# A change to a kernel

A Trainium2 kernel in raw Bass. Each change is traced through the code before it is run; then its result is given, and at the end why.

## The inputs

From the reference program:

~~~python
D_MODEL = 1024
BATCH = 1
SEQ = 1024
DEPTH = 1
DEC_BATCH = 8
DEC_SEQ = 1
PAST_LEN = 4096
PAGE_SIZE = 128
H_A = 4
DK_A = 32
DV_A = 2 * DK_A
W_A = H_A * DV_A
Q_BLOCK = 128
D_LRU = D_MODEL // 2
N_LRU_BLOCKS = 8
LRU_BLOCK = D_LRU // N_LRU_BLOCKS
CONV_W = 4
LRU_C = 8.0
H_C = 4
DH_C = 64
W_C = H_C * DH_C
DIL_PATTERNS = ((128, 1), (512, 4), (2048, 16))
MAX_WINDOW = 2048
D_MIX = W_A + D_LRU + W_C
SPLIT_SIZES = (W_A, W_A, W_A, W_A, D_LRU, D_LRU, W_C, W_C, W_C, W_C)
D_IN = sum(SPLIT_SIZES)
RMS_EPS = 1e-6
kernel_name = "hymba_diffattn_rglru_dilated_step"
_drawn_inputs = setup_inputs
def setup_inputs(seed: int = 0) -> dict:
    key = jax.random.key(seed)
    ks = jax.random.split(key, 26)
    n_pages = PAST_LEN // PAGE_SIZE
    n_used = DEC_BATCH * n_pages
    n_pool = n_used + max(1, n_used // 4)
    w_buf = min(MAX_WINDOW, PAST_LEN)
    page_table = jax.random.permutation(ks[0], n_pool)[:n_used].reshape(DEC_BATCH, n_pages).astype(jnp.int32)
    u = jax.random.uniform(ks[1], (DEPTH, D_LRU), jnp.float32, 0.9, 0.999)
    a0 = u ** (1.0 / LRU_C)
    lru_lambda = jnp.log(a0) - jnp.log1p(-a0)
    return {
        "x_prompt": _normal(ks[2], (BATCH, SEQ, D_MODEL)),
        "x_sample": _normal(ks[3], (DEC_BATCH, DEC_SEQ, D_MODEL)),
        "cache_a_k": _normal(ks[4], (DEPTH, n_pool, PAGE_SIZE, H_A, 2 * DK_A)),
        "cache_a_v": _normal(ks[5], (DEPTH, n_pool, PAGE_SIZE, H_A, DV_A)),
        "state_conv": _normal(ks[6], (DEPTH, DEC_BATCH, CONV_W - 1, D_LRU)),
        "state_lru": _normal(ks[7], (DEPTH, DEC_BATCH, D_LRU), 0.5),
        "cache_c_k": _normal(ks[8], (DEPTH, DEC_BATCH, w_buf, H_C, DH_C)),
        "cache_c_v": _normal(ks[9], (DEPTH, DEC_BATCH, w_buf, H_C, DH_C)),
        "page_table": page_table,
        "ln_pre": 1.0 + _normal(ks[10], (DEPTH, D_MODEL), 0.05),
        "ln_post": 1.0 + _normal(ks[11], (DEPTH, D_MODEL), 0.05),
        "w_in": _normal(ks[12], (DEPTH, D_MODEL, D_IN), D_MODEL ** -0.5),
        "w_out": _normal(ks[13], (DEPTH, D_MIX, D_MODEL), D_MIX ** -0.5),
        "lam_q1": _normal(ks[14], (DEPTH, DK_A), 0.1),
        "lam_k1": _normal(ks[15], (DEPTH, DK_A), 0.1),
        "lam_q2": _normal(ks[16], (DEPTH, DK_A), 0.1),
        "lam_k2": _normal(ks[17], (DEPTH, DK_A), 0.1),
        "subln_g": 1.0 + _normal(ks[18], (DEPTH, DV_A), 0.05),
        "conv_w": _normal(ks[19], (DEPTH, CONV_W, D_LRU), CONV_W ** -0.5),
        "conv_b": _normal(ks[20], (DEPTH, D_LRU), 0.01),
        "w_rgate": _normal(ks[21], (DEPTH, N_LRU_BLOCKS, LRU_BLOCK, LRU_BLOCK), LRU_BLOCK ** -0.5),
        "b_rgate": _normal(ks[22], (DEPTH, D_LRU), 0.01),
        "w_igate": _normal(ks[23], (DEPTH, N_LRU_BLOCKS, LRU_BLOCK, LRU_BLOCK), LRU_BLOCK ** -0.5),
        "b_igate": _normal(ks[24], (DEPTH, D_LRU), 0.01),
        "lru_lambda": lru_lambda,
    }
def setup_inputs(seed=0):
    import zlib
    import numpy as np
    out = dict(_drawn_inputs(seed))
    spreads = {}
    factors = {'lam_q1': 3.442,
     'lam_k1': 8.0,
     'lam_q2': 8.0,
     'lam_k2': 5.517,
     'b_rgate': 22.058,
     'b_igate': 8.0}
    for name, (base, spread) in spreads.items():
        noise = np.random.default_rng([zlib.crc32(name.encode()), seed]).standard_normal(out[name].shape)
        drawn = base * np.exp(spread * noise) if base else spread * noise
        out[name] = __import__('jax').numpy.asarray(drawn.astype(out[name].dtype))
    for name, factor in factors.items():
        out[name] = (out[name] * factor).astype(out[name].dtype)
    return out
~~~

## The kernel

This version passes the check below. Parts that the changes do not touch are left out, as marked.

~~~python
from contextlib import ExitStack
import concourse.bass as bass
from concourse import mybir
P = 128
S = 1024
NB = 8
SW = S + NB
D = 1024
KT = D // P
HA, DKA = 4, 32
HC, DHC = 4, 64
HCA = 2 * HA
W_BR = 256
DL = 512
PAGES, PAGE = 32, 128
QPP = P // PAGES
PPP = PAGE // QPP
CH = 4
NCH = PPP // CH
NK = NB * NCH
SCALE_A, SCALE_C = DKA ** -0.5, DHC ** -0.5
# ... lines 22 to 24 left out
CW = SW // 3
# ... lines 26 to 28 left out
ACT = mybir.ActivationFunctionType
# ... lines 30 to 36 stand in the diff
TI = {n: t for t, n in enumerate(NAMES)}
KEPT = ["qa0", "qa1", "qc0", "qc1", "ka0", "ka1", "kc0", "kc1", "xb0", "xb1", "xb2", "xb3"]
PASSING = [n for n in NAMES if n not in KEPT]
GATES = [n for n in NAMES if n[0] == "g"]
# ... lines 41 to 56 left out
K_AT = {k_step(n): n for n in range(NK)}
# ... lines 58 to 84 stand in the diff
TURNS = [j for j in JOBS if j[1] == "turn"]
assert len(JOB_AT) == len(JOBS)
# ... lines 87 to 93 stand in the diff
YS_AT = {51 + i + i // 4: i for i in range(8)}
assert PSTEPS + 2 * SAMPLE_AT > max(PICK_AT) and SAMPLE_AT + 15 < min(YS_AT)
# ... lines 96 to 107 left out
def build(nc, a, o):
    with ExitStack() as ctx:
        def sem(name):
            return ctx.enter_context(nc.semaphore(name))
        top = [0]
        def at(name, shape, dt=F32):
            size = 4
            for n in shape[1:]:
                size *= n
            size = -(-size // 32) * 32
            t = nc.alloc_sbuf_tensor_at(name, shape, dt, offset=top[0])
            top[0] += size
            return t
# ... lines 121 to 124 left out
        xh, xl = at("xh", [P, KT, SW], F32R), at("xl", [P, KT, SW], F32R)
# ... lines 126 to 132 left out
        PT = [at(f"PT{i}", [P, NQ, P]) for i in range(2)]
        assert top[0] <= x_end
        top[0] = base
        mh, ml = at("mh", [P, KT, SW], F32R), at("ml", [P, KT, SW], F32R)
# ... lines 137 to 145 stand in the diff
        mask_a, mask_c = at("mask_a", [P, S]), at("mask_c", [P, S])
        TMP = [at(f"TMP{i}", [P, SW]) for i in range(4)]
        v_base = top[0]
        top[0] += 2 * 4 * S
        wo = [at("wo0", [P, 2, D], F32R)]
# ... lines 151 to 157 stand in the diff
        sc = [at(f"sc{i}", [P, PPP, HCA]) for i in range(2)]
        ex = [at(f"ex{i}", [P, PPP, HCA]) for i in range(2)]
        qrep = [at(f"qrep{i}", [P, W_BR]) for i in range(2)]
        acc = at("acc", [P, W_BR])
        acc_c = at("acc_c", [P, W_BR])
# ... lines 163 to 170 left out
        lru_x, lru_e = at("lru_x", [P, S]), at("lru_e", [P, S])
# ... lines 172 to 182 left out
        wo.append(at("wo5", [P, 2, D], F32R))
        top[0] = k_base
        wo.append(at("wo6", [P, 2, D], F32R))
        top[0] = s_end
        p_base = top[0]
# ... lines 188 to 195 stand in the diff
        g_pre = at("g_pre", [P, D])
# ... lines 197 to 200 left out
        assert top[0] <= p_end
        top[0] = nat_base
# ... lines 203 to 208 stand in the diff
        x_res = [at(f"x_res{i}", [P, D]) for i in range(2)]
        top[0] = v_base - 4 * SW
        g_post = at("g_post", [P, D])
        top[0] = p_end
        us = at("us", [P, NT, NB])
# ... lines 214 to 227 left out
        ident = at("ident", [P, P])
# ... lines 229 to 234 left out
        pT = at("pT", [P, 4, 8])
# ... lines 236 to 245 left out
        c4 = at("c4", [P, 4])
        nc4 = at("nc4", [P, 4])
        sp = at("sp", [P, 6, 4])
# ... lines 249 to 256 left out
        ps = ctx.enter_context(nc.psum_tensor("ps", [P, 8, 512], F32))
        flat = ps[:].rearrange("p b n -> p (b n)")
        MB, JB, RB, VB = 4, 5, 6, 7
# ... lines 260 to 265 left out
        ck = a["cache_a_k"].rearrange("l n (q r) h d -> (l n q) (r h d)", q=QPP)
# ... lines 267 to 271 left out
        nat_out = {n: t.rearrange("l b (s p) h d -> p (l b s) (h d)", p=P)
# ... lines 273 to 276 left out
        mask_in = sem("mask_in")
# ... lines 278 to 290 stand in the diff
        gate_out = [sem(f"gate_out{i}") for i in range(3)]
# ... lines 292 to 302 left out
        early, early_out = sem("early"), sem("early_out")
        squares = sem("squares")
        roots = sem("roots")
        xn_done = sem("xn_done")
        x_turned = sem("x_turned")
        xh_done, xl_done = sem("xh_done"), sem("xl_done")
        wh_done, wl_done = sem("wh_done"), sem("wl_done")
# ... lines 310 to 315 left out
        k_used = sem("k_used")
# ... lines 317 to 337 left out
        lru_a, lru_om, lru_rt = sem("lru_a"), sem("lru_om"), sem("lru_rt")
        lru_h, lru_mix = sem("lru_h"), sem("lru_mix")
# ... lines 340 to 346 stand in the diff
        sxh_done, sxl_done, ys_out = sem("sxh_done"), sem("sxl_done"), sem("ys_out")
# ... lines 348 to 366 left out
        def passing_free(eng, name):
            i = PASSING.index(name)
            if i >= 3:
                before = PASSING[i - 3]
                if before[0] == "v":
                    eng.wait_ge(job, JOB_NO["turn", before, 1] + 1)
# ... lines 373 to 396 left out
        def stage1_over(eng):
# ... lines 398 to 400 left out
            eng.wait_ge(job_out, len(JOBS))
# ... lines 402 to 411 left out
        def _(sp):
# ... lines 413 to 416 left out
            def load_x(i):
                if i >= 3:
                    sp.wait_ge(xn_done, i - 2)
# ... lines 420 to 423 left out
            def load_w(t):
                if t >= 2:
                    sp.wait_ge(wl_done, t - 1)
# ... lines 427 to 430 left out
            sp.dma_start(ident[:], a["c_ident"]).then_inc(first_in, 16)
# ... lines 432 to 438 left out
                  .then_inc(pages_in, 16)
# ... lines 440 to 446 stand in the diff
                sp.dma_start(qrep[b][:], q_d[0, b].partition_broadcast(P)).then_inc(q_in[b], 16)
# ... lines 448 to 466 left out
            assert n_const[0] == NCONST, n_const
            cs = cn_s[0]
            sp.dma_start(cs[:, 0:2, :], a["state_conv"][0][:, 1:3, :]).then_inc(misc_out, 16)
# ... lines 470 to 475 stand in the diff
                    load_w(t + 2)
                if step == (NT - 2) * KT + 2:
                    sp.wait_ge(wl_done, NT - 1)
                    sp.dma_start(mask_a[:], a["c_mask_a"]).then_inc(mask_in, 16)
                if step == (NT - 1) * KT + 2:
                    sp.wait_ge(wl_done, NT)
                    sp.dma_start(mask_c[:], a["c_mask_c"]).then_inc(late_in, 16)
                ji = JOB_AT.get(step - 1)
                if ji is not None:
# ... lines 485 to 492 stand in the diff
                        n = (("qa", "ka"), ("va", "vc"), ("qc", "kc"), None)[arg]
                        if n is None:
                            sp.dma_start(cs[:, 2, :], r[:]).then_inc(rows_out[1], 16)
                        else:
                            for i, m in enumerate(n):
# ... lines 498 to 500 left out
                                sp.dma_start(dst, r[:, i * W_BR:(i + 1) * W_BR]).then_inc(rows_out[arg % 2], 16)
# ... lines 502 to 510 left out
                    if k == "tail" and arg == 3:
                        sp.wait_ge(job_out, ji + 1)
                        sp.dma_start(cn_p[0, 0], tail).then_inc(tail_out, 16)
                n = K_AT.get(step - 1)
                if n is not None and n % NCH == NCH - 1 and 2 <= n // NCH + 2 < NB:
# ... lines 516 to 522 stand in the diff
                if b is not None:
# ... lines 524 to 527 left out
                b = C_STEP.get(step - 1)
                if b is not None:
                    if b >= 2:
# ... lines 531 to 537 stand in the diff
                                 allow_slow_non_contiguous=True).then_inc(misc_out, 16)
                if kt == 1 and t >= 1 and t - 1 < NT and NAMES[t - 1] in STORED:
                    sp.wait_ge(gated, gate_no(t - 1, 2))
                    i = slot_of(NAMES[t - 1])
                    sp.dma_start(gate_d[GATE_AT[NAMES[t - 1]]], passing[i][:]).then_inc(gate_out[i], 16)
            sp.wait_ge(proj, ALL_CHUNKS)
            def load_wo(k):
                if k < 2:
                    sp.wait_ge(split_done, 16)
# ... lines 547 to 553 stand in the diff
                h, q = UNITS[u] if u < NU else (8, 0)
                if u == UNITS.index((HA, 2)):
                    sp.wait_ge(scored, ITEM_NO["s", UNITS.index((HA, 1)), 0] + 1)
                    sp.wait_ge(split_done, 8)
                    sp.dma_start(v_c[:], nat_out["vc"]).then_inc(vc_nat_in, 16)
# ... lines 559 to 563 left out
                if u in NORM_AT:
# ... lines 565 to 569 left out
                    sp.dma_start(TMP[2][:], gate_d[GATE_AT[f"ga{p}"]]).then_inc(norm_gate_in, 16)
                if u == MIX_C_AT - 4:
                    sp.wait_ge(lru_h, 4)
                    sp.dma_start(TMP[3][:], gate_d[GATE_AT["gc0"]]).then_inc(c_gate_in[0], 16)
# ... lines 574 to 580 stand in the diff
                             allow_slow_non_contiguous=True).then_inc(misc_out, 16)
            sp.wait_ge(ml_done, 6)
            def load_res(i):
# ... lines 584 to 587 left out
                sp.dma_start(x_res[i % 2][0:P if s < NQ else NB, :], src).then_inc(res_in[i % 2], 16)
# ... lines 589 to 604 left out
        def _(pool):
            n_link = [0]
            def link(ins):
                n_link[0] += 1
                ins.then_inc(pool_link, 1)
                pool.wait_ge(pool_link, n_link[0])
            def split_w(t):
                pool.wait_ge(wh_done, t + 1)
                if t >= 2:
                    pool.wait_ge(proj, 3 * (t - 1))
# ... lines 615 to 626 stand in the diff
                b, c = divmod(m, NCH)
                pool.indirect_dma_start(vbuf[m % 3][:].rearrange("p s d -> p (s d)"), None, cv,
                                        bass.IndirectOffsetOnAxis(ap=index[:, b:b + 1], axis=0),
                                        element_offset=c * CH * W_BR).then_inc(v_in[m % 3], 16)
# ... lines 631 to 652 stand in the diff
                    pool.wait_ge(job, JOB_NO["cpv", NB - 1, 0] + 1)
# ... lines 654 to 665 left out
            for step in range(PSTEPS):
                t, kt = divmod(step, KT)
# ... lines 668 to 679 stand in the diff
                    pool.wait_ge(gated, gate_no(TI[g], 2))
                    pool.tensor_tensor(h[:, 0:S], h[:, 0:S], passing[slot_of(g)][:, 0:S], ALU.mult).then_inc(lru_mix, 1)
                if step in SPLIT_AT:
                    split_pair(0, SPLIT_AT.index(step))
            for u in range(NU):
# ... lines 685 to 689 left out
                if u in NORM_AT:
                    p = NORM_AT[u]
                    t = tile_of[f"qa{p}"]
                    pool.wait_ge(core_out, 2 * NQ * (p + 1))
# ... lines 694 to 696 left out
                    pool.tensor_tensor(TMP[0][:, 0:S], t[:, 0:S], t[:, 0:S], ALU.mult).then_inc(sq_done, 1)
# ... lines 698 to 702 left out
                if u == MIX_C_AT:
# ... lines 704 to 710 stand in the diff
            def link(ins):
                n_link[0] += 1
                ins.then_inc(act_link, 1)
                act.wait_ge(act_link, n_link[0])
            def split_w(t):
# ... lines 716 to 718 left out
                act.activation(wh[t % 2][:], wraw[t % 2][:], ACT.Copy).then_inc(wh_done, 1)
            def x_high(i):
                s = X_ORDER[i]
                w = P if s < NQ else NB
                for h in range(2):
# ... lines 724 to 726 left out
                    act.activation(xh[:, 4 * h:4 * h + 4, s * P:s * P + w], src, ACT.Copy).then_inc(xh_done, 1)
            act.wait_ge(setup_done, 1)
            for i, s in enumerate(X_ORDER):
# ... lines 730 to 736 left out
                act.activation(rstd[0:n, i:i + 1], ss[0:n, i:i + 1], ACT.Sqrt, bias=eps[0:n, 0:1], scale=1.0 / D)\
                    .then_inc(roots, 1)
                if i in (1, 2):
                    split_w(i - 1)
# ... lines 741 to 751 stand in the diff
                d, k = dest(t), kind(t)
                if k != "kept":
# ... lines 754 to 765 stand in the diff
            def job_evac(ji):
                _, k, arg, h = JOBS[ji]
                act.wait_ge(job, ji + 1)
                if k == "param":
                    ins = act.activation(pT[:], ps[:, JB, 0:32].rearrange("p (f n) -> p f n", n=8), ACT.Copy)
# ... lines 771 to 785 left out
                elif k == "gate":
                    w, k0 = h // 2, (h % 2) * 512
                    if arg >= 1 and h == 0:
                        act.wait_ge(lru_in, arg)
                    if arg >= 1 and h == 2:
                        act.wait_ge(lru_h, arg)
                    ins = act.activation((lru_r, lru_x)[w][:, k0:k0 + 512], ps[:, JB, :], ACT.Tanh,
# ... lines 793 to 801 stand in the diff
                    act.wait_ge(acc_zero, 2)
                    if arg >= 1:
                        act.wait_ge(picked_c, arg)
                    for i in range(3):
                        ins = act.activation(acc_c[32 * i:32 * i + HC, :], ps[32 * i:32 * i + HC, JB, 0:W_BR], ACT.Copy)
                ins.then_inc(job_out, 1)
            def sample_events(step):
# ... lines 809 to 821 left out
                if step in PICK_AT:
                    b = PICK_AT[step]
                    act.wait_ge(picked, b + 1)
                    act.activation(res_a[:, b, :], ps[:, RB, 0:24], ACT.Copy).then_inc(res_done, 1)
                b = C_STEP.get(step - 9)
                if b is not None:
# ... lines 828 to 831 left out
                    act.activation(ex_c[b % 2][:], sc_c[b % 2][:], ACT.Exp, scale=SCALE_C).then_inc(exc_done, 1)
                b = C_STEP.get(step - 15)
                if b is not None:
                    act.wait_ge(picked_c, b + 1)
                    act.activation(res_c[:, b, :], ps[:, RB, 32:44], ACT.Copy).then_inc(res_c_done, 1)
            def lru_events(step):
                f = LRU_START.get(step)
                if f is not None:
                    x = tile_of[f"xb{f}"]
                    act.wait_ge(evac, 3 * (TI[f"xb{f}"] + 1))
# ... lines 842 to 868 stand in the diff
                    act.wait_ge(v_used, NCH * (b - 1))
                    act.wait_ge(ds_done, b - 1)
                act.activation(ex[b % 2][:], sc[b % 2][:], ACT.Exp, scale=SCALE_A).then_inc(ex_done, 1)
            for step in range(PSTEPS + 8):
                t, kt = divmod(step, KT)
                if kt == 0:
# ... lines 875 to 878 left out
                    if t == 1:
                        act.wait_ge(s_dve, 1)
                        act.activation(lam2[:], lam2[:], ACT.Exp).then_inc(s_act, 1)
                    if t == 2:
                        act.wait_ge(s_dve, 3)
                        link(act.activation(sp[:, 0, :], pT[:, :, 7], ACT.Abs))
                        act.activation(sp[:, 1, :], sp[:, 0, :], ACT.Exp, scale=-1.0).then_inc(s_act, 1)
# ... lines 886 to 916 left out
            def core_evac(u):
# ... lines 918 to 922 left out
                act.activation(d[r:r + 64, q * P:(q + 1) * P], ps[r:r + 64, RB, 128:256],
                               ACT.Copy).then_inc(core_out, 1)
# ... lines 925 to 930 left out
            def sample_last(i):
                if i == 1:
                    act.wait_ge(s_dve, 5)
                    act.activation(w1[:, 0, :].rearrange("p (b h) -> p b h", h=HC), m_c[:], ACT.Exp, scale=SCALE_C)
                    act.activation(ds_a[:], m_a[:], ACT.Exp, scale=SCALE_A).then_inc(s_act, 1)
                if i == 3:
                    act.wait_ge(s_dve, 6)
                    act.activation(w1[:, 2:4, :], w1[:, 2:4, :], ACT.Tanh, scale=0.5).then_inc(s_act, 1)
                if i == 5:
                    act.wait_ge(s_dve, 7)
                    act.activation(w1[:, 4, :], w1[:, 2, :], ACT.Exp)
                    act.activation(w1[:, 5, :], w1[:, 2, :], ACT.Tanh, scale=-1.0).then_inc(s_act, 1)
                if i == 7:
                    act.wait_ge(s_dve, 8)
                    act.activation(w1[:, 5, :], w1[:, 5, :], ACT.Sqrt).then_inc(s_act, 1)
                if i == 11:
                    act.wait_ge(s_pe, 2)
                    act.activation(w1[:, 9, 0:16], ps[:, VB, 64:80], ACT.Sqrt, bias=eps[:, 0:1]).then_inc(s_act, 1)
# ... lines 949 to 952 left out
            def mix_high(k):
# ... lines 954 to 956 left out
# ... lines 957 to 963 stand in the diff
                    gates_stored(act)
                    act.wait_ge(k_used, NK)
                    act.wait_ge(v_used, NK)
# ... lines 967 to 970 left out
                    act.wait_ge(attended, HA * NQ)
# ... lines 972 to 974 left out
                act.activation(wo[k][:, 0, :], wo_raw[k % 2], ACT.Copy).then_inc(woh_done, 1)
            stage1_over(act)
            for u in range(NU + 2):
# ... lines 978 to 989 left out
                if 0 <= u < NU:
# ... lines 991 to 993 left out
                    if YS_AT.get(u - 1) in (3, 7):
# ... lines 995 to 998 left out
                        act.activation(ys_raw[:, i * 512:(i + 1) * 512], ps[0:NB, VB, :], ACT.Copy).then_inc(ys_out, 1)
# ... lines 1000 to 1006 left out
            for s in range(NQ + 1):
# ... lines 1008 to 1016 left out
                act.activation(y_sb[s % 2][0:n, :], src, ACT.Square, accum_out=yss[0:n, s:s + 1]).then_inc(y_sq, 1)
# ... lines 1018 to 1021 left out
        def _(dve):
            n_link = [0]
            def link(ins):
                n_link[0] += 1
                ins.then_inc(dve_link, 1)
                dve.wait_ge(dve_link, n_link[0])
# ... lines 1028 to 1043 left out
            for i, s in enumerate(X_ORDER):
# ... lines 1045 to 1047 left out
                dve.scalar_tensor_tensor(out=xn[i % 2][0:n, :], in0=xraw[i % 3][0:n, :], scalar=rstd[0:n, i:i + 1],
                                         in1=g_pre[0:n, :], op0=ALU.mult, op1=ALU.mult).then_inc(xn_done, 1)
# ... lines 1050 to 1067 left out
            def new_scores(e):
# ... lines 1069 to 1072 left out
                if k_done[0]:
                    dve.wait_ge(k_used, k_done[0])
                link(dve.tensor_tensor(tmp, r[:, 0:W_BR], r[:, W_BR:2 * W_BR], ALU.mult))
                dve.tensor_reduce(snat[:, 8 * e:8 * e + w], tmp.rearrange("p (h d) -> p h d", d=d), AX, ALU.add)\
                   .then_inc(snat_done, 1)
                dve.wait_ge(snat_done, e + 1)
# ... lines 1079 to 1092 stand in the diff
                k_done[0] = n + 1
            def row_max(b):
                dve.wait_ge(sn_in[0], 16)
                dve.wait_ge(k_used, NCH * (b + 1))
                link(dve.tensor_reduce(mx_a[:, b, :], sc[b % 2][:].rearrange("p s h -> p h s"), AX, ALU.max))
                dve.tensor_tensor(mx_a[:, b, :], mx_a[:, b, :], sn_a[:, b, :], ALU.max).then_inc(mx_done, 1)
            def reduce_max(b):
# ... lines 1100 to 1103 left out
                dve.tensor_scalar(dg_a[:], ident[0:HCA, 0:HCA], rm_a[:, 0:1], None, ALU.mult).then_inc(mr_done, 1)
            def reduce_max_c(b):
# ... lines 1106 to 1109 left out
                dve.tensor_scalar(dg_c[:], ident[0:HC, 0:HC], rm_c[:, 0:1], None, ALU.mult).then_inc(mrc_done, 1)
# ... lines 1111 to 1120 left out
            def c_scores(b):
# ... lines 1122 to 1125 left out
                if k_done[0]:
                    dve.wait_ge(k_used, k_done[0])
# ... lines 1128 to 1165 left out
            def lru_events(step):
                f = LRU_START.get(step - 1)
                if f is not None:
                    x = tile_of[f"xb{f}"]
                    dve.wait_ge(conv_first, f + 1)
                    for j in (1, 2):
                        link(dve.scalar_tensor_tensor(out=lru_y[:, j:S], in0=x[:, 0:S - j], scalar=pT[:, f, 3 - j:4 - j],
                                                      in1=lru_y[:, j:S], op0=ALU.mult, op1=ALU.add))
                f = LRU_START.get(step - 3)
                if f is not None:
# ... lines 1176 to 1193 stand in the diff
                    dve.wait_ge(lru_in, f + 1)
                    dve.tensor_tensor_scan(h[:, 0:S], lru_e[:], lru_x[:], 0.0, ALU.mult, ALU.add).then_inc(lru_h, 1)
                    dve.wait_ge(lru_h, f + 1)
                    dve.tensor_scalar(w1[:, 10, f:f + 1], h[:, S - 1:S], 0.5, None, ALU.mult).then_inc(lru_last, 1)
            for step in range(PSTEPS + 8):
                t, kt = divmod(step, KT)
# ... lines 1200 to 1207 left out
                if step == KT - 1:
                    dve.wait_ge(consts_in, 16 * NCONST)
                    link(dve.tensor_tensor(lamp[:], lamv[:, 0:2, :], lamv[:, 2:4, :], ALU.mult))
                    dve.tensor_reduce(lam2[:], lamp[:], AX, ALU.add).then_inc(s_dve, 1)
                if step == 2 * KT - 1:
# ... lines 1213 to 1216 left out
                    dve.tensor_scalar(hb[:], pT[:, :, 5:7], 0.5, None, ALU.mult).then_inc(s_dve, 1)
                    dve.wait_ge(s_act, 2)
                    e, w = sp[:, 1, :], sp[:, 2, :]
                    dve.tensor_scalar(w, e, 1.0, None, ALU.add).then_inc(s_dve, 1)
# ... lines 1221 to 1234 left out
            def mask_scores(u):
                h, q = UNITS[u]
                w = (q + 1) * P
                scale, mask = (SCALE_A, mask_a) if h < HA else (SCALE_C, mask_c)
# ... lines 1239 to 1378 left out
            for k, n in enumerate(MIX):
                if k == 0:
                    dve.wait_ge(attended, NU)
                if k == EARLY_MIX:
# ... lines 1383 to 1392 stand in the diff
            dve.wait_ge(gpost_in, 16)
            for s in range(NQ + 1):
# ... lines 1395 to 1402 left out
                dve.tensor_tensor(y, y, x_res[s % 2][0:n, :], ALU.add).then_inc(y_add, 1)
# ... lines 1404 to 1417 stand in the diff
                pe.wait_ge(xn_done, i + 1)
                for h in range(2):
# ... lines 1420 to 1422 left out
                    for k in range(4):
# ... lines 1424 to 1437 stand in the diff
                    pe.wait_ge(job_out, ji)
                if k == "param":
                    pe.wait_ge(consts_in, 16 * NCONST)
                    for f in range(4):
                        ins = pe.transpose(ps[:, JB, 8 * f:8 * f + 8], prow[:, f * P:(f + 1) * P], ident[0:8, 0:8])
# ... lines 1443 to 1445 left out
                elif k == "rows":
                    pe.wait_ge(evac, 3 * (max(TI[n] for n in ROWS[arg]) + 1))
                    for i, n in enumerate(ROWS[arg]):
                        ins = pe.transpose(ps[0:NB, JB, i * P:(i + 1) * P], us[:, UI[n], :], ident[:])
                elif k == "tail":
                    pe.wait_ge(evac, 3 * (TI[f"xb{arg}"] + 1))
                    ins = pe.transpose(ps[0:3, JB, 0:P], tile_of[f"xb{arg}"][:, S - 3:S], ident[:])
                elif k == "gate":
                    pe.wait_ge(conv_done, arg + 1)
# ... lines 1455 to 1544 left out
            for step in range(PSTEPS):
                t, kt = divmod(step, KT)
# ... lines 1547 to 1588 left out
            def turn(u):
# ... lines 1590 to 1719 left out
~~~

## The check

Each version is built for the chip and then run in the instruction-level simulator with its race detector on. The run must end, and the outputs must be finite and agree with the reference within bounds. A version can fail by a data race, a semaphore race, a deadlock, NaN or inf, wrong values, a read of memory that it has not written, or a refusal by the build. The simulator fills memory that was never written with NaN and refuses most reads of bytes that still belong to an earlier tile.

## Change 1, to the kernel above

~~~diff
--- before.py
+++ after.py
@@ -30,7 +30,7 @@
 AX = mybir.AxisListType.X
 TILES = [("qa0", 0), ("qa1", 128), ("ka0", 256), ("ka1", 384),
          ("xb0", 1024), ("qc0", 2048), ("xb1", 1152), ("gb0", 1536), ("qc1", 2176), ("xb2", 1280), ("gb1", 1664),
-         ("xb3", 1408), ("gb2", 1792), ("kc0", 2304), ("kc1", 2432), ("gb3", 1920),
+         ("xb3", 1408), ("gb2", 1792), ("gb3", 1920), ("kc0", 2304), ("kc1", 2432),
          ("va0", 512), ("va1", 640), ("vc0", 2560), ("vc1", 2688), ("ga0", 768), ("ga1", 896), ("gc0", 2816), ("gc1", 2944)]
 NAMES = [n for n, _ in TILES]
 NT = len(TILES)
@@ -58,27 +58,28 @@
 V_AT = {v_step(m): m for m in range(NK)}
 MAX_AT = {max(k_step(NCH * b + NCH - 1), 36 + b): b for b in range(NB)}
 assert all(v_step(NCH * b) >= s + 11 for s, b in MAX_AT.items())
-MAX_LAGS = {b: (3, 4, 6, 7, 8, 10) if b < NB - 1 else (1, 2, 3, 3, 4, 6) for b in range(NB)}
+MAX_LAGS = {b: (1, 2, 3, 3, 4, 6) if b == NB - 1 else (5, 6, 9, 10, 13, 16) if b else (3, 4, 6, 7, 8, 10) for b in range(NB)}
 TURN_AT, REDUCE_AT, SPREAD_AT, SUB_AT, EXP_AT, SUM_AT = ({s + MAX_LAGS[b][i]: b for s, b in MAX_AT.items()}
                                                         for i in range(6))
 PICK_AT = {v_step(NCH * b + NCH - 1) + 4: b for b in range(NB)}
-C_STEP = {133 + 6 * b: b for b in range(NB)}
+C_STEP = {136 + 11 * b // 2: b for b in range(NB)}
 LRU_START = {42 + 20 * f: f for f in range(4)}
-assert all(s >= KT * (TI[f"xb{f}"] + 1) and s + 27 > KT * (TI[f"gb{f}"] + 1) for s, f in LRU_START.items())
-GATE_JOBS = (5, 7, 9, 11)
+assert all(s >= KT * (TI[f"xb{f}"] + 1) and s + 30 > KT * (TI[f"gb{f}"] + 1) for s, f in LRU_START.items())
+GATE_JOBS = (6, 8, 10, 12)
 JOBS = [(8 * 1 + 2, "param", 0, 0), (8 * 1 + 5, "state", 0, 0)]
 for _r, _ns in ROWS.items():
     JOBS.append((8 * (max(TI[_n] for _n in _ns) + 1) + 1, "rows", _r, 0))
 for _n in ("ka0", "ka1", "va0", "va1", "vc0", "vc1", "kc0", "kc1"):
     for _h in range(2):
-        JOBS.append((8 * (TI[_n] + 1) + 3 + 4 * _h, "turn", _n, _h))
+        _s = 8 * (TI[_n] + 1) + 3 + 3 * _h
+        JOBS.append((_s + (_s - 13 in C_STEP), "turn", _n, _h))
 for _s, _f in LRU_START.items():
     JOBS.append((_s + 2, "tail", _f, 0))
     for _i, _k in enumerate(GATE_JOBS):
         JOBS.append((_s + _k, "gate", _f, _i))
 for _s, _b in C_STEP.items():
     JOBS.append((_s + 13, "cpv", _b, 0))
-SPLIT_AT = [(NT - 2) * KT + 1, (NT - 2) * KT + 4, (NT - 1) * KT + 5, (NT - 1) * KT + 7]
+SPLIT_AT = [(NT - 2) * KT + 1, (NT - 2) * KT + 4, (NT - 1) * KT + 4, (NT - 1) * KT + 6]
 JOBS.sort()
 JOB_NO = {(k, a, h): i for i, (_, k, a, h) in enumerate(JOBS)}
 JOB_AT = {s: i for i, (s, _, _, _) in enumerate(JOBS)}
@@ -87,7 +88,7 @@
 NQ = S // P
 UNITS = [(h, q) for h in range(HA + HC) for q in range(NQ)]
 NU = len(UNITS)
-NORM_AT = {47: 0, 55: 1}
+NORM_AT = {22: 0, 38: 1}
 MIX_C_AT = 52
 SAMPLE_AT = 34
 WO_AT = {41 + k: k for k in range(KT)}
@@ -137,9 +138,9 @@
         w_base = x_end
         top[0] = w_base
         wraw = [at(f"wraw{i}", [P, KT, P]) for i in range(2)]
-        lru_y = at("lru_y", [P, S])
-        wh = [at(f"wh{i}", [P, KT, P], F32R) for i in range(2)]
-        wl = [at(f"wl{i}", [P, KT, P], F32R) for i in range(2)]
+        kbuf_w = at("kbuf2", [P, CH, W_BR])
+        wh_both, wl_both = at("wh", [P, 2, KT, P], F32R), at("wl", [P, 2, KT, P], F32R)
+        wh, wl = [wh_both[:, i] for i in range(2)], [wl_both[:, i] for i in range(2)]
         passing = [at(f"passing{i}", [P, SW]) for i in range(3)]
         w_end = top[0]
         top[0] = w_base
@@ -151,7 +152,7 @@
         w_end = max(w_end, top[0])
         top[0] = w_end
         s_base = top[0]
-        kbuf = [at(f"kbuf{i}", [P, CH, W_BR]) for i in range(2)]
+        kbuf = [at(f"kbuf{i}", [P, CH, W_BR]) for i in range(2)] + [kbuf_w]
         vbuf = [at(f"vbuf{i}", [P, CH, W_BR]) for i in range(3)]
         prod = at("prod", [P, CH, W_BR])
         s_mid = top[0]
@@ -188,8 +189,7 @@
         tile_of = {n: at(n, [P, SW]) for n in KEPT}
         xb_base = p_base + 8 * 4 * SW
         nat_base = top[0]
-        nat = at("nat", [P, NQ, P])
-        lru_r = at("lru_r", [P, S])
+        nat = [at(f"nat{i}", [P, NQ, P]) for i in range(2)]
         p_end = top[0]
         top[0] = xb_base
         xraw = [at(f"xraw{i}", [P, D]) for i in range(3)]
@@ -203,6 +203,7 @@
         wo.append(at("wo7", [P, 2, D], F32R))
         top[0] = p_base + 4 * 4 * SW
         v_c = at("v_c", [P, NQ, W_BR])
+        lru_y, lru_r = tile_of["kc0"][:, 0:S], tile_of["kc1"][:, 0:S]
         wo_raw = [tile_of[f"kc{i}"][:, 0:D] for i in range(2)]
         top[0] = xb_base
         y_sb = [at(f"y_sb{i}", [P, D]) for i in range(2)]
@@ -278,13 +279,13 @@
         late_in = sem("late_in")
         x_in = [sem(f"x_in{i}") for i in range(3)]
         w_landed = [sem(f"w_in{i}") for i in range(2)]
-        k_in = [sem(f"k_in{i}") for i in range(2)]
+        k_in = [sem(f"k_in{i}") for i in range(3)]
         v_in = [sem(f"v_in{i}") for i in range(3)]
         q_in = [sem(f"q_in{i}") for i in range(2)]
         kc_in, qc_in = sem("kc_in"), sem("qc_in")
         vc_in = [sem(f"vc_in{i}") for i in range(2)]
         sn_in = [sem("sn_in0"), sem("sn_in1")]
-        nat_out_done = sem("nat_out")
+        nat_out_done = [sem(f"nat_out{i}") for i in range(2)]
         rows_out = [sem(f"rows_out{i}") for i in range(2)]
         snat_out = sem("snat_out")
         q_out = sem("q_out")
@@ -340,7 +341,7 @@
         lru_sq = sem("lru_sq")
         lru_xi, lru_in, lru_last = sem("lru_xi"), sem("lru_in"), sem("lru_last")
         sq_done, nrm_done = sem("sq_done"), sem("nrm_done")
-        mix_c = sem("mix_c")
+        mix_c = [sem("mix_c0"), sem("mix_c1")]
         smix = sem("smix")
         tail_out = sem("tail_out")
         s_conv, ys_part = sem("s_conv"), sem("ys_part")
@@ -440,7 +441,7 @@
             sp.dma_start(quarter[:], a["c_quarter"]).then_inc(pages_in, 16)
             for i in range(3, NQ + 1):
                 load_x(i)
-            sp.wait_ge(early_out, 2)
+            sp.wait_ge(early_out, 1)
             sp.dma_start(q_d[0], rows[1][:, 0:W_BR]).then_inc(q_out, 16)
             sp.wait_ge(q_out, 16)
             for b in range(2):
@@ -470,6 +471,7 @@
             def load_kc(b):
                 for i, r in enumerate(C_ROWS):
                     sp.dma_start(kc[:, i, :], cck[b, r, :]).then_inc(kc_in, 16)
+            turn_no = [0]
             for step in range(PSTEPS + 8):
                 t, kt = divmod(step, KT)
                 if kt == 0 and 1 <= t and t + 2 < NT:
@@ -485,8 +487,10 @@
                     _, k, arg, h = JOBS[ji]
                     if k == "turn" and h == 1:
                         sp.wait_ge(job_out, ji + 1)
+                        i = turn_no[0] % 2
                         f = int(arg[2]) * P
-                        sp.dma_start(nat_out[arg[:2]][:, :, f:f + P], nat[:]).then_inc(nat_out_done, 16)
+                        sp.dma_start(nat_out[arg[:2]][:, :, f:f + P], nat[i][:]).then_inc(nat_out_done[i], 16)
+                        turn_no[0] += 1
                     if k == "rows":
                         sp.wait_ge(job_out, ji + 1)
                         r = rows[arg % 2]
@@ -516,7 +520,7 @@
                     b = n // NCH + 2
                     sp.wait_ge(k_used, n + 1)
                     sp.dma_start(qrep[b % 2][:], q_d[0, b].partition_broadcast(P)).then_inc(q_in[b % 2], 16)
-                if step == min(C_STEP) - 7:
+                if step == min(C_STEP) - 5:
                     sp.wait_ge(lru_h, 4)
                     load_kc(0)
                 b = C_STEP.get(step + 5)
@@ -531,7 +535,7 @@
                         sp.wait_ge(job, JOB_NO["cpv", b - 2, 0] + 1)
                     for i, r in enumerate(C_ROWS):
                         sp.dma_start(vc[b % 2][:, i, :], ccv[b, r, :]).then_inc(vc_in[b % 2], 16)
-                f = LRU_START.get(step - 24)
+                f = LRU_START.get(step - 28)
                 if f is not None:
                     sp.wait_ge(lru_last, f + 1)
                     sp.dma_start(lr_p[0, 0, f * P:(f + 1) * P].unsqueeze(1), w1[:, 10, f:f + 1],
@@ -547,7 +551,8 @@
                 else:
                     sp.wait_ge(wol_done, k - 1)
                 sp.dma_start(wo_raw[k % 2], w_out[k]).then_inc(wo_in[k % 2], 16)
-            sp.wait_ge(nat_out_done, 16 * 8)
+            for j in range(2):
+                sp.wait_ge(nat_out_done[j], 16 * 4)
             sp.dma_start(v_a[:], nat_out["va"]).then_inc(va_in, 16)
             gates_stored(sp)
             for u in range(NU + 1):
@@ -574,7 +579,7 @@
                 if u - 4 in NORM_AT and NORM_AT[u - 4] == 1:
                     sp.wait_ge(scored, ITEM_NO["norm", 1, 0] + 1)
                     sp.dma_start(TMP[0][:], gate_d[GATE_AT["gc1"]]).then_inc(c_gate_in[1], 16)
-            sp.wait_ge(mix_c, 1)
+            sp.wait_ge(mix_c[0], 1)
             sp.dma_start(g_post[:], a["ln_post"][0].partition_broadcast(P)).then_inc(gpost_in, 16)
             for f in range(4):
                 sp.dma_start(lr_s[0].rearrange("b (f p) -> f p b", p=P)[f], w1[:, 11, NB * f:NB * (f + 1)],
@@ -615,12 +620,12 @@
                 pool.tensor_tensor(wl[t % 2][:], wraw[t % 2][:], wh[t % 2][:].bitcast(F32), ALU.subtract)\
                     .then_inc(wl_done, 1)
             def load_k(n):
-                if n >= 2:
-                    pool.wait_ge(k_used, n - 1)
+                if n >= 3:
+                    pool.wait_ge(k_used, n - 2)
                 b, c = divmod(n, NCH)
-                pool.indirect_dma_start(kbuf[n % 2][:].rearrange("p s d -> p (s d)"), None, ck,
+                pool.indirect_dma_start(kbuf[n % 3][:].rearrange("p s d -> p (s d)"), None, ck,
                                         bass.IndirectOffsetOnAxis(ap=index[:, b:b + 1], axis=0),
-                                        element_offset=c * CH * W_BR).then_inc(k_in[n % 2], 16)
+                                        element_offset=c * CH * W_BR).then_inc(k_in[n % 3], 16)
             def load_v(m):
                 if m >= 3:
                     pool.wait_ge(v_used, m - 2)
@@ -631,22 +636,23 @@
             def sample_events(step):
                 n = K_AT.get(step - 1)
                 if n is not None:
-                    if n + 2 < NK:
-                        load_k(n + 2)
+                    if n + 3 < NK:
+                        load_k(n + 3)
                 m = V_AT.get(step - 1)
                 if m is not None and m + 3 < NK:
                     load_v(m + 3)
             split_w(0)
             split_w(1)
             pool.wait_ge(index_done, 1)
-            for n in range(2):
+            pool.wait_ge(xn_done, 6)
+            for n in range(3):
                 load_k(n)
             for m in range(3):
                 load_v(m)
             def split_pair(p, i):
                 if p == 0 and i == 0:
-                    pool.wait_ge(nat_out_done, 16 * 8)
-                    pool.wait_ge(lru_in, 4)
+                    for j in range(2):
+                        pool.wait_ge(nat_out_done[j], 16 * 4)
                     pool.wait_ge(evac, 3 * (TI["kc1"] + 1))
                 if p == 0 and i == 2:
                     pool.wait_ge(kc_used, NB)
@@ -668,12 +674,12 @@
                 if kt == 0 and 1 <= t and t + 1 < NT:
                     split_w(t + 1)
                 sample_events(step)
-                f = LRU_START.get(step - 20)
+                f = LRU_START.get(step - 23)
                 if f is not None:
                     pool.wait_ge(lru_rt, f + 1)
                     pool.wait_ge(lru_xi, f + 1)
-                    pool.tensor_tensor(lru_x[:], lru_x[:], lru_r[:], ALU.mult).then_inc(lru_in, 1)
-                f = LRU_START.get(step - 27)
+                    pool.tensor_tensor(lru_x[:], lru_x[:], lru_r, ALU.mult).then_inc(lru_in, 1)
+                f = LRU_START.get(step - 30)
                 if f is not None:
                     h, g = tile_of[f"xb{f}"], f"gb{f}"
                     pool.wait_ge(lru_last, f + 1)
@@ -704,7 +710,7 @@
                     t = tile_of["qc0"]
                     pool.wait_ge(core_out, 6 * NQ)
                     pool.wait_ge(c_gate_in[0], 16)
-                    pool.tensor_tensor(t[:, 0:S], t[:, 0:S], TMP[3][:, 0:S], ALU.mult).then_inc(mix_c, 1)
+                    pool.tensor_tensor(t[:, 0:S], t[:, 0:S], TMP[3][:, 0:S], ALU.mult).then_inc(mix_c[0], 1)
         @block.scalar
         def _(act):
             n_link = [0]
@@ -741,11 +747,7 @@
                 if i >= 1:
                     x_high(i - 1)
                 if i == 5:
-                    act.wait_ge(early, 2)
-                    act.activation(us[:, 0:2, :], ps[:, JB, 0:16].rearrange("p (t b) -> p t b", b=NB), ACT.Copy)\
-                       .then_inc(early_out, 1)
-                if i == 6:
-                    act.wait_ge(early, 3)
+                    act.wait_ge(early, 1)
                     act.activation(rows[1][:, 0:W_BR], ps[0:NB, JB, 0:W_BR], ACT.Copy).then_inc(early_out, 1)
             x_high(NQ)
             def evacuate(t):
@@ -754,12 +756,16 @@
                     passing_free(act, NAMES[t])
                 if t in (TI["xb0"], TI["xb1"], TI["xb2"], TI["xb3"]) or (t < 2):
                     act.wait_ge(xl_done, 18)
+                if NAMES[t] == "kc0":
+                    act.wait_ge(lru_om, 4)
+                if NAMES[t] == "kc1":
+                    act.wait_ge(lru_in, 4)
                 for c in range(3):
                     act.wait_ge(proj, 3 * t + c + 1)
                     src = ps[:, bank_of(t, c), 0:CW]
                     ins = act.activation(d[:, c * CW:(c + 1) * CW], src, ACT.Tanh if k == "gate" else ACT.Copy,
                                          scale=0.5 if k == "gate" else 1.0)
-                    if c == 2 and k != "gate" and t >= 2:
+                    if c == 2 and k != "gate":
                         ins = act.activation(us[:, UI[NAMES[t]], :], src[:, CW - NB:CW], ACT.Copy)
                     ins.then_inc(evac, 1)
             turn_no = [0]
@@ -793,9 +799,9 @@
                                          bias=hb[:, arg, w:w + 1], scale=0.5)
                 elif k == "turn":
                     i = turn_no[0] // 2
-                    if i >= 1:
-                        act.wait_ge(nat_out_done, 16 * i)
-                    ins = act.activation(nat[:, 4 * h:4 * h + 4, :],
+                    if i >= 2:
+                        act.wait_ge(nat_out_done[i % 2], 16 * (i // 2))
+                    ins = act.activation(nat[i % 2][:, 4 * h:4 * h + 4, :],
                                          ps[:, JB, :].rearrange("p (k n) -> p k n", n=P), ACT.Copy)
                     turn_no[0] += 1
                 elif k == "cpv":
@@ -842,27 +848,27 @@
                     act.wait_ge(job_out, JOB_NO["param", 0, 0] + 1)
                     if f >= 1:
                         act.wait_ge(lru_om, f)
-                    act.activation(lru_y[:], x[:, 0:S], ACT.Identity, bias=pT[:, f, 4:5], scale=pT[:, f, 3:4])\
+                    act.activation(lru_y, x[:, 0:S], ACT.Identity, bias=pT[:, f, 4:5], scale=pT[:, f, 3:4])\
                        .then_inc(conv_first, 1)
-                f = LRU_START.get(step - 8)
+                f = LRU_START.get(step - 10)
                 if f is not None:
                     act.wait_ge(job_out, JOB_NO["gate", f, 1] + 1)
                     if f >= 1:
                         act.wait_ge(lru_h, f)
-                    act.activation(lru_e[:], lru_r[:], ACT.Exp, bias=c4[:, f:f + 1], scale=c4[:, f:f + 1]).then_inc(lru_a, 1)
-                f = LRU_START.get(step - 10)
+                    act.activation(lru_e[:], lru_r, ACT.Exp, bias=c4[:, f:f + 1], scale=c4[:, f:f + 1]).then_inc(lru_a, 1)
+                f = LRU_START.get(step - 13)
                 if f is not None:
                     act.wait_ge(lru_a, 2 * f + 1)
-                    act.activation(lru_r[:], lru_r[:], ACT.Tanh, bias=nc4[:, f:f + 1], scale=nc4[:, f:f + 1])\
+                    act.activation(lru_r, lru_r, ACT.Tanh, bias=nc4[:, f:f + 1], scale=nc4[:, f:f + 1])\
                        .then_inc(lru_a, 1)
-                f = LRU_START.get(step - 14)
+                f = LRU_START.get(step - 16)
                 if f is not None:
                     act.wait_ge(lru_xi, f + 1)
-                    act.activation(lru_y[:], lru_e[:], ACT.Square).then_inc(lru_sq, 1)
-                f = LRU_START.get(step - 18)
+                    act.activation(lru_y, lru_e[:], ACT.Square).then_inc(lru_sq, 1)
+                f = LRU_START.get(step - 20)
                 if f is not None:
                     act.wait_ge(lru_om, f + 1)
-                    act.activation(lru_r[:], lru_r[:], ACT.Sqrt).then_inc(lru_rt, 1)
+                    act.activation(lru_r, lru_r, ACT.Sqrt).then_inc(lru_rt, 1)
             def exp_a(b):
                 act.wait_ge(sub_done, b + 1)
                 if b >= 2:
@@ -957,7 +963,7 @@
                 elif n[1] == "a":
                     act.wait_ge(nrm_done, k + 1)
                 else:
-                    act.wait_ge(mix_c, k - 5)
+                    act.wait_ge(mix_c[k - 6], 1)
                 act.activation(mh[:, k, NB:SW], tile_of[n][:, 0:S], ACT.Copy, scale=mix_scale(n)).then_inc(mh_done, 1)
             def split_wo(k):
                 if k == 0:
@@ -1079,14 +1085,14 @@
             k_done = [0]
             def k_chunk(n):
                 b, c = divmod(n, NCH)
-                dve.wait_ge(k_in[n % 2], 16 * (n // 2 + 1))
+                dve.wait_ge(k_in[n % 3], 16 * (n // 3 + 1))
                 if c == 0:
                     dve.wait_ge(q_in[b % 2], 16 * (b // 2 + 1))
                 if n >= 1:
                     dve.wait_ge(k_used, n)
                 if c == 0 and b >= 2:
                     dve.wait_ge(ex_done, b - 1)
-                link(dve.tensor_tensor(prod[:], kbuf[n % 2][:], qrep[b % 2][:].unsqueeze(1).to_broadcast([P, CH, W_BR]),
+                link(dve.tensor_tensor(prod[:], kbuf[n % 3][:], qrep[b % 2][:].unsqueeze(1).to_broadcast([P, CH, W_BR]),
                                        ALU.mult))
                 dve.tensor_reduce(sc[b % 2][:, CH * c:CH * (c + 1), :],
                                   prod[:].rearrange("p s (h d) -> p s h d", d=DKA), AX, ALU.add).then_inc(k_used, 1)
@@ -1176,18 +1182,18 @@
                     x = tile_of[f"xb{f}"]
                     dve.scalar_tensor_tensor(out=lru_y[:, 3:S], in0=x[:, 0:S - 3], scalar=pT[:, f, 0:1], in1=lru_y[:, 3:S],
                                              op0=ALU.mult, op1=ALU.add).then_inc(conv_done, 1)
-                f = LRU_START.get(step - 13)
+                f = LRU_START.get(step - 14)
                 if f is not None:
                     dve.wait_ge(job_out, JOB_NO["gate", f, 3] + 1)
-                    dve.scalar_tensor_tensor(out=lru_x[:], in0=lru_x[:], scalar=1.0, in1=lru_y[:], op0=ALU.add, op1=ALU.mult)\
+                    dve.scalar_tensor_tensor(out=lru_x[:], in0=lru_x[:], scalar=1.0, in1=lru_y, op0=ALU.add, op1=ALU.mult)\
                        .then_inc(lru_xi, 1)
-                f = LRU_START.get(step - 16)
+                f = LRU_START.get(step - 18)
                 if f is not None:
                     dve.wait_ge(lru_a, 2 * f + 2)
                     dve.wait_ge(lru_sq, f + 1)
-                    dve.scalar_tensor_tensor(out=lru_r[:], in0=lru_y[:], scalar=1.0, in1=lru_r[:], op0=ALU.add, op1=ALU.mult)\
+                    dve.scalar_tensor_tensor(out=lru_r, in0=lru_y, scalar=1.0, in1=lru_r, op0=ALU.add, op1=ALU.mult)\
                        .then_inc(lru_om, 1)
-                f = LRU_START.get(step - 22)
+                f = LRU_START.get(step - 26)
                 if f is not None:
                     h = tile_of[f"xb{f}"]
                     dve.wait_ge(job, JOB_NO["tail", f, 0] + 1)
@@ -1383,10 +1389,11 @@
                     t = tile_of["qc1"]
                     dve.wait_ge(core_out, NU)
                     dve.wait_ge(c_gate_in[1], 16)
-                    dve.tensor_tensor(t[:, 0:S], t[:, 0:S], TMP[0][:, 0:S], ALU.mult).then_inc(mix_c, 1)
+                    dve.tensor_tensor(t[:, 0:S], t[:, 0:S], TMP[0][:, 0:S], ALU.mult).then_inc(mix_c[1], 1)
                 dve.wait_ge(mh_done, k + 1)
                 if k == 6:
-                    dve.wait_ge(mix_c, 2)
+                    dve.wait_ge(mix_c[0], 1)
+                    dve.wait_ge(mix_c[1], 1)
                 dve.scalar_tensor_tensor(out=ml[:, k, NB:SW], in0=tile_of[n][:, 0:S], scalar=mix_scale(n),
                                          in1=mh[:, k, NB:SW].bitcast(F32), op0=ALU.mult, op1=ALU.subtract)\
                    .then_inc(ml_done, 1)
@@ -1404,14 +1411,14 @@
         @block.tensor
         def _(pe):
             pe.wait_ge(first_in, 32)
-            def early_q(t):
-                pe.wait_ge(wl_done, t + 1)
+            def early_q():
+                pe.wait_ge(wl_done, 2)
                 pe.wait_ge(xl_done, 2)
-                out = ps[:, JB, NB * t:NB * (t + 1)]
+                out = ps[0:NB, JB, 0:W_BR]
                 for kt in range(KT):
-                    pe.matmul(out, wh[t][:, kt, :], xh[:, kt, S:SW], start=(kt == 0), stop=False)
-                    pe.matmul(out, wh[t][:, kt, :], xl[:, kt, S:SW], start=False, stop=False)
-                    ins = pe.matmul(out, wl[t][:, kt, :], xh[:, kt, S:SW], start=False, stop=(kt == KT - 1))
+                    pe.matmul(out, xh[:, kt, S:SW], wh_both[:, :, kt, :], start=(kt == 0), stop=False)
+                    pe.matmul(out, xl[:, kt, S:SW], wh_both[:, :, kt, :], start=False, stop=False)
+                    ins = pe.matmul(out, xh[:, kt, S:SW], wl_both[:, :, kt, :], start=False, stop=(kt == KT - 1))
                 ins.then_inc(early, 1)
             for i, s in enumerate(X_ORDER):
                 n = P if s < NQ else NB
@@ -1424,14 +1431,9 @@
                         f = (4 * h + k) * P
                         ins = pe.transpose(ps[:, u % 5, k * n:(k + 1) * n], xn[i % 2][0:n, f:f + P], ident[0:n, 0:n])
                     ins.then_inc(x_turned, 1)
-                if i in (2, 4):
-                    early_q(i // 2 - 1)
-                if i == 6:
-                    pe.wait_ge(early_out, 1)
-                    for t in range(2):
-                        ins = pe.transpose(ps[0:NB, JB, t * P:(t + 1) * P], us[:, t, :], ident[:])
-                    ins.then_inc(early, 1)
-            pe.wait_ge(early_out, 2)
+                if i == 4:
+                    early_q()
+            pe.wait_ge(early_out, 1)
             def job_pe(ji):
                 _, k, arg, h = JOBS[ji]
                 if ji >= 1:
~~~

### Trace

1. Hunks in order.
   - `TILES`: gb3 moves before kc0 and kc1.
   - `MAX_LAGS` differ by row; `C_STEP`, `GATE_JOBS`, the turn steps and `SPLIT_AT` change.
   - `NORM_AT` moves to units 22 and 38.
   - lru_y's slot becomes `kbuf2`; wh and wl become two halves of `wh_both` and `wl_both`.
   - kbuf has three slots; nat has two; lru_y and lru_r become views of kc0 and kc1.
   - `k_in` has three semaphores, `nat_out_done` two, `mix_c` two.
   - SP: `early_out` 1, nat stores per slot, kc load at min-5, state store at +28.
   - Pool: `xn_done` 6, loads three ahead, the `lru_in` wait dropped from `split_pair`.
   - Scalar: one early copy, new waits in `evacuate`, us written for t < 2, lru steps shifted.
   - Vector: k slots modulo 3, lru steps, mix waits. Tensor: `early_q` is one group with x stationary.

2. Job table. NT = 24, PSTEPS = 192; xb0..3 are tiles 4, 6, 9, 11; gb0..3 are 7, 10, 12, 13; kc0, kc1 are 14, 15; va0..vc1 are 16..19. C_STEP = 136, 141, 147, 152, 158, 163, 169, 174, so cpv falls at 149, 154, 160, 165, 171, 176, 182, 187. Turns: 27, 30, 35, 38, 123, 126, 131, 134, 139, 142, 147, 150, 155, 158, 163, 166. Rows: 33, 97, 129, 161. Tails: 44, 64, 84, 104. Gates: 48-54, 68-74, 88-94, 108-114, even. Param and state: 10, 13. No step repeats, so `assert len(JOB_AT) == len(JOBS)` holds. The LRU assert: 42 ≥ 40, 62 ≥ 56, 82 ≥ 80, 102 ≥ 96; 72 > 64, 92 > 88, 112 > 104, 132 > 112.

3. Space. In the w area a [P, S] buffer (4096 B) gives way to kbuf2, 4·256·4 = 4096 B. wh_both is 2·8·128·4 = 8192 B, as before. nat grows by 4096 B and lru_r leaves with 4096 B. The totals do not change.

4. Is kbuf2 safe where it lies? It sits at w_base + 8192, under TMP[0] of the second stage (mask_a and mask_c take the first 8192 B). TMP[0] is written at `if u in NORM_AT` after `core_out` 16, far downstream of Vector's last `k_chunk`. At start, nothing printed occupies that slot.

5. k slots. `load_k(n)` waits `k_used` n - 2, which says chunk n - 3 is consumed. n = 3 waits 1 and takes slot 0; n = 33 waits 31; n = 63 waits 61 and takes slot 0. Vector waits 16·(n//3 + 1): 16, 16, 16, 32, and 352 at n = 63, which is slot 0's 22nd load. One load is in flight per semaphore.

6. Does `pool.wait_ge(xn_done, 6)` close a cycle? It stands after `split_w(0)` and `split_w(1)`, which `early_q` needs through `wl_done` 2. The normalising on Vector needs SP loads and Scalar roots, not k or v chunks. SP's `load_x` waits only `xn_done`. The printed lines contain no cycle.

7. `early_q`. Stationary `xh[:, kt, S:SW]` is [128, 8], moving `wh_both[:, :, kt, :]` is [128, 2, 128] = 256 columns, and out is [8, 256] in bank 5, 1 KiB. The product is q transposed relative to before, so dropping the PE transposes is consistent. The only start is at kt = 0. The Trainium skill does not say how the builder compares a 2-D output with a 3-D moving operand; the element counts agree. The X transposes use banks 0-4. Scalar waits `early` 1 at i = 5, Tensor issues at i = 4, and `x_high(4)` needs only transposes issued earlier. Job 0 follows `pe.wait_ge(early_out, 1)`. wh[0] is rewritten for tile 2 only after tile 0's projections, issued after `early_q` (matmuls complete in program order); Scalar's own wait line is left out.

8. us for qa0 and qa1: formerly by the early copy, now by `if c == 2 and k != "gate"`, before `ins.then_inc(evac, 1)`. Still three increments per tile. The rows job waits `evac`, so its read is written and ordered.

9. lru_y in kc0, lru_r in kc1. Last pass f = 3, start 102: gates 108-114, exp 112, tanh 115, lru_xi 116, Square 118, om 120, Sqrt 122, product 125, scan 128. kc0's evacuation waits `lru_om` 4; Vector's om is the last reader of lru_y, and the gate matmuls finished before `job_out` of gate 3, awaited ahead of `lru_xi`. kc1's evacuation waits `lru_in` 4, the last reader of lru_r. Rewrites between f: y waits `lru_om` f, r waits `lru_in` f, e and x wait `lru_h` f. Each overwrite has its wait.

10. Can those waits lock Scalar? kc0 comes due about step 120; om needs Scalar's tanh at 115 and Square at 118, both earlier in Scalar's stream. kc1 comes due about 128; Pool's product at 125 needs Sqrt at 122. Pool's `split_w(17)` stands at step 128, after it. No cycle in the visible lines.

11. Passing slots: gb3 (fourth passing tile) reuses gb0's. gb0's multiply is at 72, gb3's evacuation near 112. va0, va1, vc0 near 136, 144, 152 follow multiplies at 92, 112, 132.

12. nat. Turn pair i writes `nat[i % 2]`; for i ≥ 2 it waits `nat_out_done[i % 2]` for 16·(i//2): i = 2 waits 16 on slot 0, i = 7 waits 48 on slot 1. Each slot stores four times, so 16·4 is right in both places. The removed `lru_in` wait of `split_pair` protected old lru_r bytes; those are nat[1] now, covered by the store wait, and `evac` of kc1 implies `lru_in` 4 anyway.

13. C chain. Rows 2 run at 129 and SP stores them at 130; `load_kc(0)` and the step+5 events stand at 131, after it. kc waits `lru_h` 4, met at 128. Split item 2 at 188 follows kc's last use near 174 and cpv at 187. Spacing drops from 6 to 5; the printed parts guard by count (`picked_c`, cpv b - 2). Other waits are left out.

14. A chain lags: is exp at s + 13 too late? The assert only gives v_step ≥ s + 11. If a v chunk stood at s + 11 and waited `ex_done` on Tensor, Scalar could meet an evacuation needing later projections before its exp. `v_step` and that chunk are left out, so this stays open.

15. `NORM_AT`: `core_out` 16 and 32 are due before units 22 and 38. SP loads gc1 into TMP[0] at 42 after `scored` of norm 1. The norm's PSUM use is left out. `mix_c`: k = 6 waits [0], k = 7 waits [1], Vector both, SP [0]. This removes two engines' increments meeting one wait.

16. Weighing: the riskiest new access is lru_y and lru_r inside kc0 and kc1, closed by `act.wait_ge(lru_om, 4)` and `act.wait_ge(lru_in, 4)`. No printed line gives a fault. A deadlock through the longer lags is the leading remaining doubt. The forecast is a pass.

Verdict before the run: it passes the check (chance of passing: 71 in 100).

### Result

The version passed the check. It also gave the right result on a Trainium2 chip.

## Why change 1 passed

A near version failed with a semaphore race:

~~~text
SemaphoreRace: DVE (I-4491) increments semaphore 212:mix_c from 1 to 2 and is not ordered after SP (I-465)'s wait for it >= 1, which can be met by Pool (I-1172) (incremented it to 1) and also by this update: on hardware the wait may pass after either.
~~~

From that version to this one:

~~~diff
--- before.py
+++ after.py
@@ -342,5 +342,5 @@
         lru_xi, lru_in, lru_last = sem("lru_xi"), sem("lru_in"), sem("lru_last")
         sq_done, nrm_done = sem("sq_done"), sem("nrm_done")
-        mix_c = sem("mix_c")
+        mix_c = [sem("mix_c0"), sem("mix_c1")]
         smix = sem("smix")
         tail_out = sem("tail_out")
@@ -580,5 +580,5 @@
                     sp.wait_ge(scored, ITEM_NO["norm", 1, 0] + 1)
                     sp.dma_start(TMP[0][:], gate_d[GATE_AT["gc1"]]).then_inc(c_gate_in[1], 16)
-            sp.wait_ge(mix_c, 1)
+            sp.wait_ge(mix_c[0], 1)
             sp.dma_start(g_post[:], a["ln_post"][0].partition_broadcast(P)).then_inc(gpost_in, 16)
             for f in range(4):
@@ -711,5 +711,5 @@
                     pool.wait_ge(core_out, 6 * NQ)
                     pool.wait_ge(c_gate_in[0], 16)
-                    pool.tensor_tensor(t[:, 0:S], t[:, 0:S], TMP[3][:, 0:S], ALU.mult).then_inc(mix_c, 1)
+                    pool.tensor_tensor(t[:, 0:S], t[:, 0:S], TMP[3][:, 0:S], ALU.mult).then_inc(mix_c[0], 1)
         @block.scalar
         def _(act):
@@ -964,5 +964,5 @@
                     act.wait_ge(nrm_done, k + 1)
                 else:
-                    act.wait_ge(mix_c, k - 5)
+                    act.wait_ge(mix_c[k - 6], 1)
                 act.activation(mh[:, k, NB:SW], tile_of[n][:, 0:S], ACT.Copy, scale=mix_scale(n)).then_inc(mh_done, 1)
             def split_wo(k):
@@ -1390,8 +1390,9 @@
                     dve.wait_ge(core_out, NU)
                     dve.wait_ge(c_gate_in[1], 16)
-                    dve.tensor_tensor(t[:, 0:S], t[:, 0:S], TMP[0][:, 0:S], ALU.mult).then_inc(mix_c, 1)
+                    dve.tensor_tensor(t[:, 0:S], t[:, 0:S], TMP[0][:, 0:S], ALU.mult).then_inc(mix_c[1], 1)
                 dve.wait_ge(mh_done, k + 1)
                 if k == 6:
-                    dve.wait_ge(mix_c, 2)
+                    dve.wait_ge(mix_c[0], 1)
+                    dve.wait_ge(mix_c[1], 1)
                 dve.scalar_tensor_tensor(out=ml[:, k, NB:SW], in0=tile_of[n][:, 0:S], scalar=mix_scale(n),
                                          in1=mh[:, k, NB:SW].bitcast(F32), op0=ALU.mult, op1=ALU.subtract)\
~~~

The easiest place to break is the move of `NORM_AT` to units 22 and 38 while `MIX_C_AT = 52` stays. Two engines report a finished gate product: Pool for `qc0`, Vector for `qc1`. With one `mix_c`, nothing printed orders Vector's increment against Pool's, so SP's `sp.wait_ge(mix_c, 1)` can pass after either. The message says exactly this: Vector's update from 1 to 2 is not ordered after SP's wait, which either engine can meet.

The rule behind the message: an increment that a wait does not count must be ordered after that wait or after the increments that the wait counts. `mix_c = [sem("mix_c0"), sem("mix_c1")]` gives each engine its own semaphore. SP and `mix_high(6)` now wait for Pool's alone.

Data hang on it. `g_post` starts at `v_base - 4 * SW`, which is `TMP[3]`, and Pool reads `TMP[3]` in its product. A wait passed by Vector's increment could let the load overwrite it, or let Scalar copy an ungated `qc0` (not run).

The kernel before the change also had one `mix_c`. Its order was likely this: Pool's product at 52 preceded its square at 55, and SP at unit 59 waited on `scored` of norm 1. With norm 1 at 38 that order is gone. The linking lines are partly left out.

The trace in hindsight. The forecast was right. Step 15 decided it: "This removes two engines' increments meeting one wait." It did not see that moving `NORM_AT` made the split necessary, nor that `g_post` shares `TMP[3]`, and step 16 named the lru views as riskiest instead.

Step 13 is false in "Spacing drops from 6 to 5": `C_STEP` runs 136, 141, 147, 152, 158, 163, 169, 174, gaps alternating 5 and 6.

Step 11 argues from step offsets, not from a wait. Steps 4, 7, 13, 14 and 15 lean on left-out lines. The pass settles, for the simulator, the 3-D moving operand of step 7 and the deadlock doubt of step 14; the separate chip run gave the right result too.

To carry over. When a schedule move reorders work around a counting semaphore that two engines increment, check that each increment that a wait for a lower count does not count is ordered after that wait or after the increments it counts, or give each engine its own semaphore.
